# A change to a kernel

A Trainium2 kernel in raw Bass. Each change is traced through the code before it is run; then its result is given, and at the end why.

## The inputs

From the reference program:

~~~python
D_MODEL = 1024
BATCH = 1
SEQ = 512
DEPTH = 2
DEC_BATCH = 8
DEC_SEQ = 1
PAST_LEN = 4096
PAGE_SIZE = 128
N_MIXERS = 2
N_ML = (DEPTH + 1) // 2
N_GD = DEPTH // 2
N_MEM = 256
D_FF = 2816
FFN_RES = 0.5
EPS = 1e-6
ML_HEADS = 4
ML_DV = D_MODEL // ML_HEADS
ML_DQK = ML_DV // 2
ML_CHUNK = 64
ML_PROJ = 2 * ML_HEADS * ML_DQK + 2 * D_MODEL + 2 * ML_HEADS
GD_HEADS = 8
GD_DK = 128
GD_DV = D_MODEL // GD_HEADS
GD_CONV = 4
GD_CHUNK = 64
GD_QKV = 2 * GD_HEADS * GD_DK + GD_HEADS * GD_DV
GD_PROJ = GD_QKV + GD_HEADS * GD_DV + 2 * GD_HEADS
XA_HEADS = 4
XA_DH = D_MODEL // XA_HEADS
kernel_name = 'hybrid_mlstm_gdn_macaron_memory_step'
~~~

The reference program's inputs, by name, type and shape:

~~~text
x_prompt: float32 [1, 512, 1024]
x_sample: float32 [8, 1, 1024]
mem_prompt: float32 [1, 256, 1024]
cache_mem_k: float32 [2, 8, 256, 4, 256]
cache_mem_v: float32 [2, 8, 256, 4, 256]
state_mlstm_C: float32 [1, 8, 4, 128, 256]
state_mlstm_n: float32 [1, 8, 4, 128]
state_mlstm_m: float32 [1, 8, 4]
state_gdn_S: float32 [1, 8, 8, 128, 128]
state_gdn_conv: float32 [1, 8, 3, 3072]
g_ffn1: float32 [2, 1024]
ffn1_w_gate: float32 [2, 1024, 2816]
ffn1_w_up: float32 [2, 1024, 2816]
ffn1_w_down: float32 [2, 2816, 1024]
g_mix: float32 [2, 1024]
ml_w_in: float32 [1, 1024, 3080]
ml_b_i: float32 [1, 4]
ml_b_f: float32 [1, 4]
ml_g_head: float32 [1, 1024]
ml_w_out: float32 [1, 1024, 1024]
gd_w_in: float32 [1, 1024, 4112]
gd_conv_w: float32 [1, 4, 3072]
gd_a_log: float32 [1, 8]
gd_dt_bias: float32 [1, 8]
gd_g_out: float32 [1, 128]
gd_w_out: float32 [1, 1024, 1024]
g_xattn: float32 [2, 1024]
g_mem: float32 [2, 1024]
xa_w_q: float32 [2, 1024, 1024]
xa_w_k: float32 [2, 1024, 1024]
xa_w_v: float32 [2, 1024, 1024]
xa_w_o: float32 [2, 1024, 1024]
g_ffn2: float32 [2, 1024]
ffn2_w_gate: float32 [2, 1024, 2816]
ffn2_w_up: float32 [2, 1024, 2816]
ffn2_w_down: float32 [2, 2816, 1024]
g_final: float32 [1024]
~~~

## The kernel

This version passes the check below. Parts that the changes do not touch are left out, as marked.

~~~python
from contextlib import ExitStack, contextmanager
import concourse.bass as bass
from concourse import mybir
ALU = mybir.AluOpType
ACT = mybir.ActivationFunctionType
AX = mybir.AxisListType
F32 = mybir.dt.float32
F32R = mybir.dt.float32r
BF16 = mybir.dt.bfloat16
P = 128
D = 1024
KC = D // P
LP = 512
NS = 8
T = LP + NS
TH = T // 2
# ... lines 17 to 19 left out
NTG = 5
TG = T // NTG
# ... lines 22 to 24 left out
XD = D // XH
# ... lines 26 to 28 left out
EPS = 1e-6
# ... lines 30 to 33 left out
        self.eng, self.sem, self.base, self.k, self.i, self.per = eng, sem, 0, 0, None, 0
    def link(self, ins):
        self.k += 1
        ins.then_inc(self.sem, 1)
        n = self.base + self.k
        self.eng.wait_ge(self.sem, n if self.i is None else self.i * self.per + n)
# ... lines 40 to 49 left out
        self.sem, self.n, self.at = sem, len(names), {x: k + 1 for k, x in enumerate(names)}
# ... lines 51 to 55 left out
        ins.then_inc(self.sem, 1)
    def wait(self, eng, *name, r=0):
        eng.wait_ge(self.sem, r * self.n + self.at[name])
def halves(ap):
    return ap.rearrange("p (a b) -> p a b", a=2)
def program(nc, a, o):
    with ExitStack() as ctx:
        def sb(name, shape, dt=F32):
            return ctx.enter_context(nc.sbuf_tensor(name, shape, dt))
        def sem(name):
            return ctx.enter_context(nc.semaphore(name))
        x = sb("x", [P, KC, T])
        base_xg = nc.sbuf_base
        xg_hi = sb("xg_hi", [P, KC, T], F32R)
        xg_lo = sb("xg_lo", [P, KC, T], F32R)
        fg = nc.alloc_sbuf_tensor_at("fg", [P, KC, T], F32, offset=base_xg)
        base_raw = nc.sbuf_base
        raw = sb("raw", [P, 4, FH * P])
        w_hi = sb("w_hi", [P, 2, FH * P], F32R)
        w_lo = sb("w_lo", [P, 2, FH * P], F32R)
        base_R = nc.sbuf_base
        R = sb("R", [P, T])
        ssq = sb("ssq", [P, T])
        base_sq = nc.sbuf_base
        sq = sb("sq", [P, 2, T])
        base_tmp = nc.sbuf_base
        tmp = sb("tmp", [P, 3, T + 4])
        two = sb("two", [72, NS])
        two_r = sb("two_r", [72, NS], F32R)
        ident = sb("ident", [P, P])
        ones = sb("ones", [P, P])
        pick = sb("pick", [P, 80])
        rowS = sb("rowS", [P, P])
        causal = sb("causal", [P, P], BF16)
# ... lines 90 to 97 stand in the diff
        keep = sb("keep", [P, 952])
        base = nc.sbuf_base
        room = 2 * FC * T * 4
        ctx.enter_context(nc.sbuf_tensor("region", [P, room // 4], F32))
        def placed(start, room):
            at = [start]
            def put(name, shape, dt=F32):
                n = 4
                for k in shape[1:]:
                    n *= k
                t = nc.alloc_sbuf_tensor_at(name, shape, dt, offset=at[0])
                at[0] += (n + 31) // 32 * 32
                assert at[0] <= start + room, (name, at[0] - start - room)
                return t
            return put
        NP = FC
        AT_HID, AT_T = 12288, room - 2 * 4 * 4 * TH * 4
        assert AT_HID + FC * T * 4 <= AT_T
        wS = nc.alloc_sbuf_tensor_at("wS", [P, 4, 4, P], F32, offset=base)
        wq7 = nc.alloc_sbuf_tensor_at("wq7", [P, 2, 4, P], F32R, offset=base + 8192)
        hid = nc.alloc_sbuf_tensor_at("hid", [P, FC, T], F32, offset=base + AT_HID)
        hid_lo = nc.alloc_sbuf_tensor_at("hid_lo", [P, FC, T], F32R, offset=base + AT_HID)
        Bf = nc.alloc_sbuf_tensor_at("Bf", [P, KC, T], F32, offset=base + AT_HID + 4 * T * 4)
        Tf = nc.alloc_sbuf_tensor_at("Tf", [P, 4, 4, TH], F32, offset=base + AT_HID + 12 * T * 4)
        T_hi = nc.alloc_sbuf_tensor_at("T_hi", [P, 4, 4, TH], F32R, offset=base + AT_T)
        T_lo = nc.alloc_sbuf_tensor_at("T_lo", [P, 4, 4, TH], F32R, offset=base + AT_T + 4 * 4 * TH * 4)
        w2_hi = nc.alloc_sbuf_tensor_at("w2_hi", [P, KC * P], F32R, offset=base + AT_T + 3 * 4 * TH * 4)
        w2_lo = nc.alloc_sbuf_tensor_at("w2_lo", [P, KC * P], F32R, offset=base + AT_T + 7 * 4 * TH * 4)
        wraw = nc.alloc_sbuf_tensor_at("wraw", [P, 2, 4, 4, P], F32, offset=base_raw)
        wq = nc.alloc_sbuf_tensor_at("wq", [P, 7, 2, 4, P], F32R, offset=base_raw + 16384)
        snap = nc.alloc_sbuf_tensor_at("snap", [P, 2, 3, TH], F32, offset=base_tmp)
        def hid_high():
            at_t = lambda t, k: base + AT_T + t * 4 * TH * 4 + (k // 2) * 4 * 4 * TH * 4 + (k % 2) * T * 4
            at = ([base + T * 4 * k for k in range(3)] + [at_t(0, k) for k in range(4)] + [at_t(3, k) for k in range(4)]
                  + [base_keep + 400 * 4, base + 6240, base + 6240 + T * 4]
                  + [at_t(1, k) for k in range(4)] + [at_t(2, k) for k in range(4)])
            return [nc.alloc_sbuf_tensor_at(f"hid_hi{n}", [P, T], F32R, offset=p) for n, p in enumerate(at)]
        hid_hi = hid_high()
        ACC = ctx.enter_context(nc.psum_tensor("ACC", [P, 4, 512], F32))
        M = ctx.enter_context(nc.psum_tensor("M", [P, 4, 512], F32))
        w_in = [sem(f"w_in{s}") for s in range(4)]
        w_hi_done = sem("w_hi_done")
        w_split = sem("w_split")
        mm_done = sem("mm_done")
        acc_free = sem("acc_free")
        silu_done = sem("silu_done")
        q_in = [sem(f"q_in{b}") for b in range(2)]
        q_sum = sem("q_sum")
        q_high = sem("q_high")
        q_split = sem("q_split")
        q_mm = sem("q_mm")
        q_snap = sem("q_snap")
        q_post = sem("q_post")
        q_gate = sem("q_gate")
        q_hid = sem("q_hid")
        hid_hi_done = sem("hid_hi_done")
        t_b = sem("t_b")
        t_f = sem("t_f")
        t_hi = sem("t_hi")
        t_ready = sem("t_ready")
        hid_ready = sem("hid_ready")
        xg_hi_done = sem("xg_hi_done")
        xg_ready = sem("xg_ready")
        sq_done = sem("sq_done")
        ssq_added = sem("ssq_added")
# ... lines 163 to 169 stand in the diff
        ins_done = sem("ins_done")
        stored = sem("stored")
        cv_acc = sem("cv_acc")
        cv_silu = sem("cv_silu")
        VEC = ["g_ffn1:0", "g_ffn1:1", "g_mix:0", "g_mix:1", "g_xattn:0", "g_xattn:1", "g_mem:0", "g_mem:1",
               "g_ffn2:0", "g_ffn2:1", "g_final", "ml_g_head:0"]
        vec_at = {v: KC * n for n, v in enumerate(VEC)}
        def gcol(name, c):
            return cols[:, vec_at[name] + c:vec_at[name] + c + 1]
        class Phase:
            pass
        phases = []
        def phase(name, kind, units, kn, src, **more):
            p = Phase()
            p.name, p.kind, p.units, p.kn, p.src = name, kind, units, kn, src
            p.u0 = sum(q.units for q in phases)
            p.per_tile = 2 if kind == "down" else 1
            p.t0 = sum(q.units // q.per_tile for q in phases)
            p.norm = more.get("norm")
            p.gain = more.get("gain")
            p.res = more.get("res")
            p.factor = more.get("factor", 1.0)
            p.layer = more.get("layer", 0)
            p.ff = more.get("ff")
            p.rhs = more.get("rhs")
            p.n0 = more.get("n0", 0)
            phases.append(p)
            return p
        def cols_src(w):
            full = w.shape[1] // P * P
            v = w[:, 0:full].rearrange("(k p) (n c) -> n p k c", p=P, c=P)
            return lambda n: v[n] if isinstance(n, int) else v[bass.ds(n, 1)].rearrange("o p k c -> (o p) k c")
        n_norm = [0]
        n_res = [1]
# ... lines 204 to 244 left out
        GD_K = phase("gd_k", "conv", 8, KC, by4(cols_src(a["gd_w_in"][0][:, 1024:2048])), norm=n_norm[0], n0=8)
        GD_Q = phase("gd_q", "conv", 8, KC, by4(cols_src(a["gd_w_in"][0][:, 0:1024])), n0=0)
        GD_V = phase("gd_v", "conv", 8, KC, by4(cols_src(a["gd_w_in"][0][:, 2048:3072])), n0=16)
# ... lines 248 to 260 left out
        xin = put("xin", [P, TB, D])
        xin_s = put("xin_s", [NS, D])
# ... lines 263 to 269 left out
        ml_vN = put("ml_vN", [P, TB, D])
# ... lines 271 to 282 left out
        ml_v72 = nc.alloc_sbuf_tensor_at("ml_v72", [72, D], F32R, offset=base_tmp)
# ... lines 284 to 289 left out
        ml_mrow = ssq[0:1, 0:LP]
# ... lines 291 to 303 left out
        memN = nc.alloc_sbuf_tensor_at("memN", [P, MT, D], F32, offset=at_v)
        vN = nc.alloc_sbuf_tensor_at("vN", [P, MT, D], F32, offset=at_v)
        vN_hi = nc.alloc_sbuf_tensor_at("vN_hi", [P, MT, D], F32R, offset=at_mem)
        vN_lo = nc.alloc_sbuf_tensor_at("vN_lo", [P, MT, D], F32R, offset=at_mem + MT * D * 4)
        kN = nc.alloc_sbuf_tensor_at("kN", [P, MT, D], F32, offset=at_pr)
# ... lines 309 to 316 left out
        cache = put("cache", [P, RING, MT, D])
        k01 = [nc.alloc_sbuf_tensor_at(f"k01_{b}", [P, MT, D], F32, offset=base + b * KC * NMEM * 4) for b in range(2)]
# ... lines 319 to 339 left out
        k72 = nc.alloc_sbuf_tensor_at("k72", [72, D], F32R, offset=rest_g + TB * GH * P * 4)
        u72 = nc.alloc_sbuf_tensor_at("u72", [72, D], F32R, offset=at_yg)
# ... lines 342 to 379 left out
                return memg_hi, memg_lo
            return xg_hi, xg_lo
        def pe_unit(pe, ph, j, i, extra=None, apart=True):
            t = j // 2 if ph.per_tile == 2 else j
            pair, slot = t % 2, j % 2
            u = ph.u0 + j
            tau = ph.t0 + t
            hi, lo = rhs_of(ph)
            k0 = (j % 2) * FH if ph.per_tile == 2 else 0
            first, last = (j % 2 == 0, j % 2 == 1) if ph.per_tile == 2 else (True, True)
            pe.wait_ge(w_split, i * 4 + (u + 1))
            if first and not (tau < 2 and isinstance(i, int) and i == 0):
                pe.wait_ge(acc_free, i * (4 // ph.per_tile) + (tau - 1))
            sides = range(1 if ph.kind == "memkv" else 2)
            if apart and len(sides) == 2:
                order = [(k, [h]) for h in sides for k in range(ph.kn)]
            else:
                order = [(k, sides) for k in range(ph.kn)]
            for n, (k, these) in enumerate(order):
                wh = w_hi[:, slot, k * P:(k + 1) * P]
                wl = w_lo[:, slot, k * P:(k + 1) * P]
                begin, end = first and k == 0, last and k == ph.kn - 1
                if extra and n * ph.kn % len(order) == 0:
                    extra(n * ph.kn // len(order))
                for h in these:
                    if ph.kind == "memkv":
                        out, m = ACC[:, 2 * pair, 0:NMEM], slice(0, NMEM)
                    else:
                        out, m = ACC[:, 2 * pair + h, 0:TH], slice(h * TH, h * TH + TH)
                    xh = hid_hi[k0 + k][:, m] if ph.kind == "down" else hi[:, k0 + k, m]
                    xl = hid_lo[:, k0 + k, m] if ph.kind == "down" else lo[:, k0 + k, m]
                    pe.matmul(out, wh, xh, start=begin, stop=False)
                    pe.matmul(out, wh, xl, start=False, stop=False)
                    mm = pe.matmul(out, wl, xh, start=False, stop=end)
# ... lines 414 to 434 stand in the diff
                        pe.wait_ge(hid_ready, FC * ph.ff + FH * j + k + 1)
                    if (j, k) in at:
                        at[j, k]()
                    if k == 2 and j in low:
                        low[j]()
                    if 2 * k == ph.kn and j == 0 and second:
                        second()
                    if k == 5 and j in mid:
                        mid[j]()
                if j in before:
                    before[j]()
                if ph.kind == "down" and j % 2 == 0:
                    pe.wait_ge(q_post, Q.post(ph.ff, NP - 1, "12" if j == 0 else "21"))
                pe_unit(pe, ph, j, 0, extra, not (j == 0 and (r is not None or (0 in mid or (0, 4) in at) and not second) or j < 2 and ph.kind == "down"))
                if j == 0 and r is not None:
                    pe_norm_tok(pe, r)
            if before or mid or low:
                assert ph.units == 8
                for j in range(4):
                    if 4 + j in before:
                        before[4 + j]()
                    def extra(k, j=j):
                        if (4 + j, k) in at:
                            at[4 + j, k]()
                        if k == 2 and 4 + j in low:
                            low[4 + j]()
                        if k == 5 and 4 + j in mid:
                            mid[4 + j]()
                    pe_unit(pe, ph, j, 1, extra)
            elif ph.units > 4:
                with pe.Fori(1, ph.units // 4) as i:
                    for j in range(4):
                        pe_unit(pe, ph, j, i)
        def sp_phase(sp, ph, first=True, others=True, after={}):
# ... lines 469 to 501 left out
        def split_next(split, eng, ph, j):
            q = ph.next
            u = q.u0 + j - 2
            n = q.kn * P
            s = j % 2
            if split is act_split:
                eng.wait_ge(w_in[j - 2], 16 * (u // 4 + 1))
                eng.wait_ge(mm_done, u - 1)
                eng.activation(w_hi[:, s, 0:n], raw[:, j - 2, 0:n], ACT.Copy).then_inc(w_hi_done, 1)
            else:
                eng.wait_ge(w_hi_done, u + 1)
                eng.tensor_tensor(w_lo[:, s, 0:n], raw[:, j - 2, 0:n], w_hi[:, s, 0:n].bitcast(F32),
                                  ALU.subtract).then_inc(w_split, 1)
        def act_chunk(act, c, res, gain, ready):
            ready()
            to = fg if gain == "g_final" else xg_hi
            act.activation(to[:, c, :], x[:, c, :], ACT.Copy, scale=gcol(gain, c)).then_inc(xg_hi_done, 1)
            if c == 0:
                act.activation(ssq[:], x[:, c, :], ACT.Square).then_inc(sq_done, 1)
            else:
                if c > 2:
                    act.wait_ge(ssq_added, (KC - 1) * res + c - 2)
                elif res > 0:
                    act.wait_ge(ssq_added, (KC - 1) * res)
                act.activation(sq[:, c % 2, :], x[:, c, :], ACT.Square).then_inc(sq_done, 1)
        def dve_chunk(dve, c, res, gain):
            dve.wait_ge(xg_hi_done, KC * res + c + 1)
            dve.scalar_tensor_tensor(xg_lo[:, c, :], x[:, c, :], gcol(gain, c), xg_hi[:, c, :].bitcast(F32),
                                     ALU.mult, ALU.subtract).then_inc(xg_ready, 1)
        def pool_chunks(pool, res):
            for c in range(1, KC):
                pool.wait_ge(sq_done, KC * res + c + 1)
                if c > 1:
                    pool.wait_ge(ssq_added, (KC - 1) * res + c - 1)
                pool.tensor_tensor(ssq[:], ssq[:], sq[:, c % 2, :], ALU.add).then_inc(ssq_added, 1)
# ... lines 537 to 553 stand in the diff
            its = ph.units // 4
            assert not after or its == 2
            def step(i, j, last):
                if first and 4 * i + j in first:
                    first[4 * i + j]()
                split_ahead(act_split, act, ph, i, j, last)
                if ph.res is not None and (ph.kind == "out" or j % 2 == 1):
                    c = 4 * i + j if ph.kind == "out" else 2 * i + j // 2
                    if c == 0 and first_write:
                        first_write()
                    act_chunk(act, c, ph.res, ph.gain, lambda: act.wait_ge(acc_free, ph.t0 + c + 1))
                if ph.kind == "conv":
                    conv_silu(act, 8 * GD_CONV.index(ph) + 4 * i + j - 1)
                if ph.kind == "memkv":
                    act_memkv(act, ph, 4 * i + j)
                if after and 4 * i + j in after:
                    after[4 * i + j]()
            start = 0
            if ph.kind in ("proj", "projz") and its > 1 and not after:
                with act.Fori(start, its - 1) as i:
                    for j in range(4):
                        step(i, j, False)
            elif its > 1:
                for i in range(its - 1):
                    for j in range(4):
                        step(i, j, False)
            for j in range(4):
                step(its - 1, j, True)
        def act_memkv(act, ph, u):
            to = kT if ph.n0 == 0 else vT
            act.wait_ge(mm_done, ph.u0 + u + 1)
            act.wait_ge(acc_free, ph.t0 + u)
            act.activation(to[:, u, :], ACC[:, 2 * (u % 2), 0:NMEM], ACT.Copy).then_inc(acc_free, 1)
        def sqb(q):
            return (ssq if q % 2 == 0 else tmp[:, 2])[:, 0:LP]
# ... lines 589 to 600 left out
        def dve_phase(dve, own, ph, after={}, first={}):
# ... lines 602 to 610 left out
            def conv_step(i, j, last):
# ... lines 612 to 617 left out
                dve.tensor_tensor(halves(tmp[:, s, 3:3 + T]), acc_of(s), halves(R[:]), ALU.mult).then_inc(acc_free, 1)
# ... lines 619 to 632 left out
            def unit_step(i, j, last):
                if ph.kind == "conv":
# ... lines 635 to 644 left out
                if ph.res is not None:
                    c = 2 * i + t if ph.per_tile == 2 else 4 * i + t
                    y = acc_of(pair)
                    if ph.kind == "down":
                        y = halves(tmp[:, 1 + c % 2, 0:T])
                        own.link(dve.tensor_tensor(y, acc_of(pair), halves(R[:]), ALU.mult))
                    dve.scalar_tensor_tensor(halves(x[:, c, :]), y, ph.factor, halves(x[:, c, :]),
# ... lines 652 to 654 left out
                elif ph.kind == "q":
                    n = 4 * i + j
                    dve.tensor_tensor(halves(tmp[:, 2, 0:T]), acc_of(pair), halves(R[:]), ALU.mult).then_inc(acc_free, 1)
# ... lines 658 to 667 left out
                elif ph.kind in ("proj", "projz"):
# ... lines 669 to 671 left out
                    dve.tensor_tensor(dst, acc_of(pair), halves(R[:]), ALU.mult).then_inc(acc_free, 1)
# ... lines 673 to 716 left out
        def zeros72(n):
            return pick[0:72, 0:1].to_broadcast([72, n])
        su_pe = steps("su_pe", [("x", b) for b in range(TB)] + ["vec", "conv"])
        su_dve = steps("su_dve", [("x", b) for b in range(TB)] + ["xs", "conv"])
# ... lines 721 to 741 left out
        at_act = steps("at_act", ["msq", "memr", "memhi", "khi", ("kvN", 0), ("kvN", 1), "e8", ("kvN", 2), ("e", 0), ("kvN", 3),
# ... lines 743 to 778 left out
        def pe_setup(pe):
# ... lines 780 to 788 left out
            su_dve.wait(pe, "x", 0)
# ... lines 790 to 793 left out
            su_dve.wait(pe, "xs")
            su_act.wait(pe, "x", TB - 1)
        def pe_conv(pe):
            su_pool.wait(pe, "const")
            pe.wait_ge(ins_done, 16 * (len(SETUP) - NVEC))
            su_pe.done(pe.transpose(M[:, 1, 416:512], conv_in[:], ident[0:96, 0:96]), "conv")
# ... lines 800 to 803 left out
        def dve_setup(dve, own):
            def block(b):
                su_pe.wait(dve, "x", b)
                su_dve.done(dve.tensor_copy(x_to(b, 0), x_from(b, 0)), "x", b)
# ... lines 808 to 812 left out
            su_dve.done(dve.tensor_copy(x[:, :, LP:T], ACC[:, 0, 256:256 + KC * NS].rearrange("p (c t) -> p c t", t=NS)), "xs")
            first_split_dve(dve, 0)
            def squares(c):
# ... lines 816 to 818 left out
                dve.tensor_tensor(ssq[:], ssq[:], sq[:, c % 2, :], ALU.add).then_inc(ssq_added, 1)
# ... lines 820 to 828 left out
            su_pe.wait(dve, "conv")
            su_dve.done(dve.tensor_copy(convw[:], M[:, 1, 416:512]), "conv")
            su_pool.wait(dve, "const")
            own.link(dve.tensor_copy(two_r[:], two[:]))
        def act_setup(act):
# ... lines 834 to 837 left out
            su_dve.wait(act, "xs")
            su_act.wait(act, "x", TB - 1)
            def squares(c):
                if c > 2:
                    act.wait_ge(ssq_added, c - 2)
                act.activation(ssq[:] if c == 0 else sq[:, c % 2, :], x[:, c, :], ACT.Square).then_inc(sq_done, 1)
# ... lines 844 to 859 left out
        def pool_setup(pool, own):
# ... lines 861 to 864 left out
            own.link(pool.memset(ones[:], 1.0))
            own.link(pool.memset(mhalf[:], -0.5))
# ... lines 867 to 873 left out
        class Quads:
# ... lines 875 to 917 left out
            def bank(self, u, name):
                a = (ACC[:, 1], ACC[:, 0], ACC[:, 2]) if u % 2 == 0 else (M[:, 2], ACC[:, 3], M[:, 3])
                return a[{"2": 0, "1": 1, "6": 1, "7": 1, "4": 1, "5": 2, "3": 2}[name]][:, 0:TH]
            def operand(self, name, k):
                if name in "123":
                    c, m = (k if name == "1" else 4 + k), (slice(TH, T) if name == "3" else slice(0, TH))
# ... lines 924 to 1050 left out
            def act_x(self, act, gain, first):
                if first:
                    su_pool.wait(act, "const")
                    su_pe.wait(act, "conv")
# ... lines 1055 to 1061 left out
            def dve_t(self, dve, f, t):
                b11, b12, b21, b22 = [Bf[:, 4 * i:4 * i + 4, h * TH:h * TH + TH] for i in range(2) for h in range(2)]
# ... lines 1064 to 1072 left out
            def plain_bank(self, j):
                return M[:, 2:4, 0:TH] if j == 2 else acc_of(j % 2)
            def plain(self, pe, j, k, h):
                m = slice(h * TH, h * TH + TH)
# ... lines 1077 to 1082 left out
            def pe_plain(self, pe, ph, first):
# ... lines 1084 to 1087 left out
                    if k == KC - 1:
                        mm.then_inc(mm_done, 1)
                def ready(k):
                    pe.wait_ge(xg_ready, KC * r + k + 1)
                pe.wait_ge(w_split, u0 + 1)
                if first:
                    for k in range(2):
                        ready(k)
                        both(0, k)
                    pe.wait_ge(w_split, u0 + 2)
                    for k in range(2):
                        both(1, k)
                    for k in range(2, KC):
                        if k == 4:
                            pe_conv(pe)
                        ready(k)
                        for j in range(2):
                            both(j, k)
                else:
                    pe.wait_ge(acc_free, t0 - 1)
                    for k in range(KC):
                        ready(k)
                        both(0, k)
                    pe_norm_tok(pe, r)
                    pe.wait_ge(w_split, u0 + 2)
                    pe.wait_ge(acc_free, t0)
                    for h in range(2):
                        for k in range(KC):
                            mm = self.plain(pe, 1, k, h)
                    mm.then_inc(mm_done, 1)
                for j in (2, 3):
                    pe.wait_ge(w_split, u0 + j + 1)
                    if j == 3:
                        pe.wait_ge(acc_free, t0 + 2)
# ... lines 1122 to 1142 stand in the diff
                    self.third_high(act, ph, first)
                self.act_x(act, "g_ffn1:0" if first else prev.gain, first)
                for t in range(2 if first else 3):
                    self.act_t(act, ph, f, t)
                act_split(act, ph, 0, 1, 2)
                act.wait_ge(acc_free, ph.t0 + 1)
                act.activation(tmp[:, 1, 0:T], tmp[:, 0, 0:T], ACT.Silu).then_inc(silu_done, 1)
                if first:
                    self.act_t(act, ph, f, 2)
                self.high(act, ph, 2, "12")
                self.high(act, ph, 2, "4")
                self.act_t(act, ph, f, 3)
                act.wait_ge(acc_free, ph.t0 + 3)
                act.activation(tmp[:, 1, 0:T], tmp[:, 0, 0:T], ACT.Silu).then_inc(silu_done, 1)
                self.high(act, ph, 2, "57")
                self.high(act, ph, 2, "63")
            def dve_plain(self, dve, own, ph, first):
                f, r = ph.ff, ph.norm
                def gate(n):
                    dve.wait_ge(mm_done, ph.u0 + 2 * n + 1)
                    dve.tensor_tensor(halves(tmp[:, 0, 0:T]), self.plain_bank(2 * n), halves(R[:]), ALU.mult).then_inc(acc_free, 1)
                def up(n):
                    dve.wait_ge(mm_done, ph.u0 + 2 * n + 2)
                    dve.wait_ge(silu_done, FC * f + n + 1)
                    dve.tensor_tensor(halves(hid[:, n]), acc_of(1), halves(tmp[:, 1, 0:T]), ALU.mult).then_inc(acc_free, 1)
                if not first:
                    self.third_low(dve, ph)
                if first:
                    dve_mean(dve, r)
                    self.dve_t(dve, f, 0)
                    self.dve_t(dve, f, 1)
                else:
                    self.dve_t(dve, f, 0)
                    self.dve_t(dve, f, 1)
                    dve_mean(dve, r)
# ... lines 1178 to 1184 stand in the diff
                    up(0)
                    self.dve_t(dve, f, 2)
                    self.dve_t(dve, f, 3)
                    self.dve_t_low(dve, f, 0)
                    self.dve_t_low(dve, f, 1)
                else:
                    self.dve_t_low(dve, f, 1)
                    dve_split(dve, ph, 0, 1, 2)
                    up(0)
                self.total(dve, f, 2, "57")
                gate(1)
                self.total(dve, f, 2, "6")
                self.low(dve, ph, 2, "12")
                self.total(dve, f, 2, "3")
                self.dve_t_low(dve, f, 2)
                self.low(dve, ph, 2, "4")
                up(1)
                self.low(dve, ph, 2, "57")
                self.low(dve, ph, 2, "63")
                self.dve_t_low(dve, f, 3)
            def total(self, dve, f, u, name):
                self.raw_wait(dve, f, u)
                if u > 2:
                    dve.wait_ge(q_split, self.split(f, u - 1, "57" if name == "57" else "63"))
                q = lambda n: self.quarter(u, n)
                if name == "57":
                    dve.tensor_tensor(wS[:, 0:2], q("21").unsqueeze(1).to_broadcast([P, 2, 4, P]), wraw[:, u % 2, 1:3],
                                      ALU.subtract).then_inc(q_sum, 1)
                    return
                dve.wait_ge(q_sum, self.summed(f, u, "57" if name == "6" else "6"))
                a, b = {"6": (q("11"), wS[:, 0]), "3": (q("12"), wS[:, 2])}[name]
                dve.tensor_tensor(wS[:, 2 if name == "6" else 3], a, b, ALU.subtract).then_inc(q_sum, 1)
            def keep_part(self, act, ph, u, n):
                f = ph.ff
# ... lines 1219 to 1289 left out
            def c1(self, dve, f, u):
                dve.wait_ge(q_mm, self.made(f, u, "3"))
                dve.wait_ge(q_snap, self.snapped(f, u, 3))
                sums = ACC[:, 1:3, 0:TH] if u % 2 == 0 else M[:, 2:4, 0:TH]
                dve.tensor_tensor(halves(self.to(u, 0)), sums, snap[:, u % 2, 0:3:2], ALU.add).then_inc(q_post, 1)
            def c11(self, dve, f, u):
                dve.wait_ge(q_mm, self.made(f, u, "2"))
                dve.wait_ge(q_snap, self.snapped(f, u, 1))
                dve.tensor_tensor(self.to(u, 0)[:, 0:TH], self.bank(u, "2"), snap[:, u % 2, 0], ALU.add).then_inc(q_post, 1)
            def c12(self, dve, f, u):
                dve.wait_ge(q_mm, self.made(f, u, "3"))
                dve.wait_ge(q_snap, self.snapped(f, u, 3))
                dve.tensor_tensor(self.to(u, 0)[:, TH:T], self.bank(u, "3"), snap[:, u % 2, 2], ALU.add).then_inc(q_post, 1)
            def c22(self, dve, f, u):
                dve.wait_ge(q_mm, self.made(f, u, "7"))
                dve.wait_ge(q_snap, self.snapped(f, u, 2))
                dve.tensor_tensor(self.to(u, 1)[:, TH:T], self.bank(u, "7"), snap[:, u % 2, 1], ALU.add).then_inc(q_post, 1)
            def c21(self, dve, f, u):
                dve.wait_ge(q_mm, self.made(f, u, "4"))
                dve.tensor_tensor(self.to(u, 1)[:, 0:TH], self.bank(u, "4"), self.scale(u, 1)[:, 0:TH], ALU.mult).then_inc(q_post, 1)
            def to(self, u, t):
                return hid[:, u - 1 + t] if u % 2 else sq[:, t]
            def scale(self, u, t):
                return sq[:, t] if u % 2 else R[:]
# ... lines 1314 to 1316 left out
            def half2(self, dve, f, u):
                self.scaled_wait(dve, f, u, 1)
                dve.wait_ge(q_post, self.post(f, u, "22"))
                y = self.to(u, 1)[:, TH:T]
                dve.tensor_tensor(y, y, self.scale(u, 1)[:, TH:T], ALU.mult)
# ... lines 1322 to 1406 left out
        def act_mem(act, own, l, ready):
            def squares():
                ready()
                act.wait_ge(at_in, 16 * (l + 1))
                for m in range(MT):
                    ins = act.activation(memT[:].rearrange("p c m -> p (c m)")[:, m * D:(m + 1) * D], memN[:, m, :],
                                         ACT.Square, accum_out=macc[:, m:m + 1])
                at_act.done(ins, "msq")
# ... lines 1415 to 1425 left out
        def dve_mem(dve, own, l):
            def mean():
                at_act.wait(dve, "msq", r=l)
                at_dve.done(dve.tensor_scalar(macc, macc, 1.0 / D, EPS, ALU.mult, ALU.add), "ms")
# ... lines 1430 to 1439 left out
        def pool_mem(pool, l):
            at_dve.wait(pool, "ms", r=l)
            at_pool.done(pool.tensor_tensor(rm, macc, mhalf[:, 0:MT], ALU.pow), "r")
# ... lines 1443 to 1492 left out
        def pe_queries(pe, l, phs):
# ... lines 1494 to 1498 left out
            def spread(b):
# ... lines 1500 to 1503 left out
                for d in range(2):
                    mm = pe.matmul(M[:, 2 * (b % 2) + d, :], two_r[:, b:b + 1].to_broadcast([72, P]),
# ... lines 1506 to 1595 left out
        q72 = nc.alloc_sbuf_tensor_at("q72", [72, D], F32R, offset=base_sq)
# ... lines 1597 to 1648 left out
        def dve_scores(dve, own, l):
            def by_token():
                at_pe.wait(dve, "q8", r=l)
                v = lambda ap: ap.rearrange("p (a b) -> p a b", a=2)
                own.link(dve.tensor_copy(q72[:], zeros72(D)))
# ... lines 1654 to 1687 left out
        def dve_attn(dve, own, l):
# ... lines 1689 to 1696 left out
            def normed(h):
                at_act.wait(dve, "e", h, r=l)
                own.link(dve.reciprocal(rd4, den4))
                at_dve.done(dve.tensor_tensor(pr[h % 2][:], pr[h % 2][:], rd4.unsqueeze(2).to_broadcast([P, TB, NMEM]), ALU.mult), "pn", h)
# ... lines 1701 to 1741 left out
        ml_dve = steps("ml_dve", ["graw", "rows", "sb", ("kw", 0), ("kw", 1), ("kw", 2), ("kw", 3), ("dg", 0), "n", "n8", "k8"]
# ... lines 1743 to 1756 left out
        class MLstm:
# ... lines 1758 to 1807 left out
            def pe_hooks(self, pe):
                def small_rows():
# ... lines 1810 to 1817 left out
                    for h in range(MLH):
                        mm = pe.matmul(M[:, 1, 64 + 25 * h:89 + 25 * h], ident[self.g4, h:h + 1].to_broadcast([MLH, P]),
                                       self.rse[:, 0:25], start=True, stop=True)
                    ml_pe.done(mm, "small")
                def value_rows(c):
                    pe.wait_ge(acc_free, ML_V.t0 + c + 1)
                    if c == 0:
                        ml_dve.wait(pe, "sb")
# ... lines 1826 to 1841 left out
                def sample_norm():
                    ml_dve.wait(pe, "n")
                    pe.matmul(M[:, 3, 64:96], ones[:], ml_t8[:, 3, 0:32], start=True, stop=True)
                    pe.matmul(M[:, 3, 96:128], ones[:], ml_t8[:, 9, 0:32], start=True, stop=True)
# ... lines 1846 to 1860 left out
                def norm_row():
                    ml_dve.wait(pe, "k8")
                    for b in range(TB):
                        mm = pe.matmul(M[0:1, 3, :], ones[:, 0:1], ml_kw[:, b, :], start=b == 0, stop=b == TB - 1)
# ... lines 1865 to 1880 left out
                def outputs(h):
# ... lines 1882 to 1894 left out
                    for b in range(TB):
                        for t in range(b + 1):
                            at = self.off[t] + (b - t) * P
                            mm = pe.matmul(M[:, 3, b:b + 1], ml_PT[:, at:at + P], ones[:, 0:1], start=t == 0, stop=t == b)
# ... lines 1899 to 1906 left out
                def sample_sums():
                    ml_dve.wait(pe, "sq8")
                    ml_pe.done(pe.matmul(M[:, 2, 64:128], ones[:], ml_t8[:, 8, :], start=True, stop=True), "nsq8")
# ... lines 1910 to 1922 left out
            def squares(self, pe, h):
# ... lines 1924 to 1928 left out
                for b in range(TB):
                    for e in range(1 if halved else 2):
                        mm = pe.matmul(M[:, 3, 4 + b:5 + b], self.sq()[:, e * TB + b], ones[:, 0:1],
                                       start=e == 0, stop=halved or e == 1)
                ml_pe.done(mm, "nsq", h)
            def spread(self, pe, h):
                ml_pool.wait(pe, "rt", h)
                for b in range(TB):
                    r = self.by_head(self.rt, h)[:, b:b + 1]
                    mm = pe.matmul(M[:, 2, b * P:(b + 1) * P], r.to_broadcast([P, P]), ident[:], start=True, stop=True)
# ... lines 1939 to 1965 left out
            def act_hooks(self, act, own):
                g = self.g4
                def gate_logs():
# ... lines 1969 to 1972 left out
                    ml_act.done(act.activation(rw[3][g], rw[3][g], ACT.Ln, bias=ones[g, 0:1]), "lnf")
# ... lines 1974 to 1981 left out
                def maxima():
                    act.wait_ge(ml_mb_st, 16)
                    for h in range(MLH):
                        act.dma_start(ml_Mb[h], scr_m[h:h + 1, :].to_broadcast([P, LP])).then_inc(ml_mb[h], 16)
                def weights_keys():
                    ml_dve.wait(act, "sb")
# ... lines 1988 to 2080 left out
            def dve_hooks(self, dve, own):
# ... lines 2082 to 2085 left out
                def raw_rows():
                    ml_pe.wait(dve, "gates")
                    dve.tensor_tensor(v2(rw[0][g]), M[g, 2:4, 0:TH], halves(R[g]), ALU.mult)
                    ml_dve.done(dve.tensor_tensor(v2(rw[1][g]), M[32:36, 2:4, 0:TH], halves(R[32:36]), ALU.mult), "graw")
                def rows_one():
# ... lines 2091 to 2093 left out
                    own.link(dve.tensor_tensor_scan(rw[5][g, 0:LP], ones[g, 0:1].to_broadcast([MLH, LP]), rw[4][g, 0:LP], 0.0,
# ... lines 2095 to 2107 left out
                def columns():
# ... lines 2109 to 2113 left out
                    ml_dve.done(dve.tensor_tensor(self.wS.rearrange("p (b h) -> p b h", h=MLH),
                                                  self.uT.rearrange("p (b h) -> p b h", h=MLH),
                                                  self.SB[:, :, 24].unsqueeze(1).to_broadcast([P, TB, MLH]), ALU.subtract), "sb")
                def keys(b):
                    ml_act.wait(dve, "ex")
                    ml_pe.wait(dve, "kT", b)
                    ml_dve.done(dve.tensor_tensor(ml_kw[:, b].rearrange("p (h d) -> p h d", h=MLH),
                                                  M[:, 2 + b % 2].rearrange("p (h d) -> p h d", h=MLH),
                                                  self.wS[:, b * MLH:(b + 1) * MLH].unsqueeze(2).to_broadcast([P, MLH, P]),
                                                  ALU.mult), "kw", b)
                def masked(h):
# ... lines 2125 to 2127 left out
                    ml_dve.done(dve.tensor_tensor(ml_Dg, ml_Mb[h].rearrange("p (b t) -> p b t", b=TB),
                                                  causal[:].unsqueeze(1).to_broadcast([P, TB, P]), ALU.add), "dg", h)
# ... lines 2130 to 2138 left out
                def sample_norm_two():
# ... lines 2140 to 2146 left out
                    own.link(dve.tensor_scalar(t8(5), t8(5), EPS, None, ALU.mult))
                    own.link(dve.tensor_tensor(t8(1), h4(M[:, 3, 96:128]), wk, ALU.mult))
                    ml_dve.done(dve.tensor_copy(ml_n0[:], M[0:32, 3, 128:256]), "n8")
                def sample_keys():
                    ml_pe.wait(dve, "k8")
                    own.link(dve.tensor_copy(ml_k72[:], zeros72(512)))
                    for r in (0, 32):
                        ins = dve.tensor_tensor(ml_k72[r:r + NS, :].rearrange("p (h d) -> p h d", h=MLH),
                                                M[0:NS, 3, :].rearrange("p (h d) -> p h d", h=MLH),
                                                self.wkT.unsqueeze(2).to_broadcast([NS, MLH, P]), ALU.mult)
# ... lines 2157 to 2182 left out
            def means(self, dve, own, h):
# ... lines 2184 to 2191 left out
                own.link(dve.tensor_scalar(n, n, EPS, None, ALU.mult))
# ... lines 2193 to 2199 left out
            def sample_outputs(self, dve, own):
# ... lines 2201 to 2203 left out
                own.link(dve.tensor_tensor(heb(6), v8, t8(1).unsqueeze(2).to_broadcast([P, MLH, 2, NS]), ALU.mult))
                own.link(dve.tensor_tensor(heb(7), heb(7), self.SB[:, :, 0:8].unsqueeze(2).to_broadcast([P, MLH, 2, NS]), ALU.mult))
# ... lines 2206 to 2208 left out
                own.link(dve.tensor_copy(ml_v72[:], zeros72(D)))
# ... lines 2210 to 2245 left out
            def sample_scaled(self, dve, own):
# ... lines 2247 to 2250 left out
                own.link(dve.tensor_tensor(heb(0), heb(7), t8(11).unsqueeze(2).to_broadcast([P, MLH, 2, NS]), ALU.mult))
                own.link(dve.tensor_tensor(cb(0), cb(0), self.gain.unsqueeze(2).to_broadcast([P, KC, NS]), ALU.mult))
# ... lines 2253 to 2266 left out
            def pool(self, pool, own):
# ... lines 2268 to 2270 left out
                def roots(h):
                    ml_dve.wait(pool, "ms", h)
                    ml_pool.done(pool.tensor_tensor(self.by_head(self.rt, h), self.by_head(self.nk, h), mhalf[:, 0:4], ALU.pow), "rt", h)
# ... lines 2274 to 2294 left out
                ml_pool.done(pool.tensor_tensor(ml_t8[:, 11, 0:32], ml_t8[:, 10, 0:32], mhalf[:, 0:32], ALU.pow), "r8")
                roots(3)
        def pe_gates(pe, n):
            pe.wait_ge(g_split, n + 1)
            hi, lo = (gm_hi, gm_lo) if n == 0 else (gg_hi, gg_lo)
            for k in range(KC):
                for h in range(2):
                    out, m = M[:, 2 + h - n, 0:TH], slice(h * TH, h * TH + TH)
# ... lines 2303 to 2366 left out
        class Gdn:
# ... lines 2368 to 2393 left out
            def per(self, ap, c, g):
                return ap[:, c * GH + 4 * g:c * GH + 4 * g + 4].unsqueeze(2).to_broadcast([P, 4, P])
# ... lines 2396 to 2473 left out
            def pe_prepare(self, pe):
# ... lines 2475 to 2497 left out
                def small():
# ... lines 2499 to 2505 left out
                    for h in range(GH):
                        mm = pe.matmul(M[:, 0, 64 + 20 * h:84 + 20 * h], ident[g8, h:h + 1].to_broadcast([GH, P]),
                                       self.gsh[:, 0:20], start=True, stop=True)
                    gd_pe.done(mm, "small")
                def decays(c):
# ... lines 2511 to 2515 left out
                    for g in G2:
                        gd_pe.done(self.heads(g, lambda h, q: pe.matmul(M[:, g, q], ident[self.g8, h:h + 1].to_broadcast([GH, P]),
# ... lines 2518 to 2536 left out
                def sample_sums():
                    gd_act.wait(pe, "s8")
                    gd_pe.done(pe.matmul(M[:, 3, 0:P], ones[:], self.s8, start=True, stop=True), "n8")
                def sample_rows():
                    gd_dve.wait(pe, "qk8")
                    gd_pe.done(pe.matmul(M[:, 2, 0:64], ones[:], self.gs8, start=True, stop=True), "qk8")
# ... lines 2543 to 2557 left out
            def pe(self, pe):
# ... lines 2559 to 2656 left out
                def norms(c):
                    r = lambda h: self.rs[:, c * GH + h:c * GH + h + 1].to_broadcast([P, P])
# ... lines 2659 to 2728 left out
                gd_pe.done(pe.matmul(ACC[:, 2, 64:128], ones[:], self.gs8, start=True, stop=True), "fs8")
# ... lines 2730 to 2748 left out
            def act_prepare(self, act, own):
# ... lines 2750 to 2757 left out
                def decay_logs():
                    own.link(act.activation(sp_r[:], sp_r[:], ACT.Ln, bias=ones[g, 0:1]))
                    gd_act.done(act.activation(lt_r[:], lt_r[:], ACT.Ln, bias=ones[g, 0:1]), "lg")
# ... lines 2761 to 2919 left out
            def dve_prepare(self, dve, own):
# ... lines 2921 to 2926 left out
                def raw_rows():
                    gd_pe.wait(dve, "gates")
                    dve.tensor_tensor(v2(lb_r[:]), M[0:GH, 1:3, 0:TH], halves(R[0:GH]), ALU.mult)
                    gd_dve.done(dve.tensor_tensor(v2(la_r[:]), M[32:40, 1:3, 0:TH], halves(R[32:40]), ALU.mult), "graw")
                def rows():
# ... lines 2932 to 2937 left out
                    for b in range(TB):
                        dve.tensor_tensor_scan(gamr[:, b * P:(b + 1) * P], ones[g, 0:1].to_broadcast([GH, P]),
# ... lines 2940 to 2950 left out
                def key_norms():
                    gd_pe.wait(dve, "kT")
                    gd_dve.done(dve.tensor_scalar(by_chunk(self.kn), turned_sums(3), EPS, None, ALU.add), "kn")
# ... lines 2954 to 2968 left out
                def query_norms():
                    gd_pe.wait(dve, "qT")
                    gd_dve.done(dve.tensor_scalar(by_chunk(self.qn), turned_sums(2), EPS, EPS * P, ALU.add, ALU.mult), "qn")
# ... lines 2972 to 2992 left out
                def sample_conv():
                    cs = cst[:].rearrange("p n (b j) -> p n b j", j=3)
                    acc, one = [gms[:, k].rearrange("p (n b) -> p n b", b=NS) for k in range(2)]
                    cw = lambda j: convw[:, j * 24:(j + 1) * 24].unsqueeze(2).to_broadcast([P, 24, NS])
# ... lines 2997 to 3009 left out
                def substitute(j0, j1):
                    for j in range(j0, j1):
                        shape = [P, j + 1, 31 - j]
                        part = Wp[:, 0:(j + 1) * (31 - j)].rearrange("p (i t) -> p i t", t=31 - j)
                        own.link(dve.tensor_tensor(part, W[:, 0:j + 1, j:j + 1].to_broadcast(shape),
                                                   blk[:, j, j + 1:32].unsqueeze(1).to_broadcast(shape), ALU.mult))
# ... lines 3016 to 3023 left out
                def sample_norms():
                    gd_pe.wait(dve, "n8")
                    own.link(dve.tensor_scalar(self.s8, M[:, 3, 0:P], EPS, None, ALU.add))
# ... lines 3027 to 3066 left out
            def dve(self, dve, own):
# ... lines 3068 to 3177 left out
                own.link(dve.tensor_copy(u72[:], zeros72(D)))
# ... lines 3179 to 3185 left out
                gd_dve.done(dve.tensor_scalar(self.gs8, ACC[:, 2, 64:128], 1.0 / P, EPS, ALU.mult, ALU.add), "ms8")
# ... lines 3187 to 3198 left out
            def pool(self, pool, own):
# ... lines 3200 to 3213 left out
                gd_pool.done(pool.tensor_tensor(k72[:], zeros72(D), zeros72(D), ALU.mult), "kz")
# ... lines 3215 to 3238 left out
        yf = put("yf", [P, TB + 1, D])
# ... lines 3240 to 3245 left out
        def pe_final(pe):
# ... lines 3247 to 3258 left out
            for b in range(TB + 1):
                n = fi_size(b)
                mm = pe.matmul(ACC[0:n, 0, b:b + 1], ssq[:, b * P:b * P + n], ones[:, 0:1], start=True, stop=True)
            mm.then_inc(nrm_tok, 1)
            pe.wait_ge(nrm_ms, NRES + 1)
# ... lines 3264 to 3269 left out
        def act_final(act):
            act.wait_ge(nrm_pow, NRES + 1)
# ... lines 3272 to 3275 left out
        def dve_final(dve, own):
            dve.wait_ge(nrm_tok, N_NORM + 1)
            own.link(dve.memset(rfin[:], 1.0))
            own.link(dve.tensor_scalar(rfin[:, 0:TB], ACC[:, 0, 0:TB], 1.0 / D, EPS, ALU.mult, ALU.add))
            dve.tensor_scalar(rfin[0:NS, TB:TB + 1], ACC[0:NS, 0, TB:TB + 1], 1.0 / D, EPS, ALU.mult, ALU.add).then_inc(nrm_ms, 1)
            dve.wait_ge(nrm_pow, NRES + 1)
# ... lines 3282 to 3286 left out
        def pool_final(pool, res):
            for c in range(1, KC):
# ... lines 3289 to 3291 left out
                pool.tensor_tensor(ssq[:], ssq[:], sq[:, c % 2, :], ALU.add).then_inc(ssq_added, 1)
            pool.wait_ge(nrm_ms, NRES + 1)
            pool.tensor_tensor(rfin[:, 0:TB + 1], rfin[:, 0:TB + 1], mhalf[:, 0:TB + 1], ALU.pow).then_inc(nrm_pow, 1)
# ... lines 3295 to 3509 left out
_OUTS = [("y_prompt", (LP, D), (1, LP, D)), ("y_sample", (NS, D), (NS, 1, D)),
         ("mem_k", (2, NMEM, D), (2, 1, NMEM, XH, XD)), ("mem_v", (2, NMEM, D), (2, 1, NMEM, XH, XD)),
# ... lines 3512 to 3532 left out
~~~

## The check

Each version is built for the chip and then run in the instruction-level simulator with its race detector on. The run must end, and the outputs must be finite and agree with the reference within bounds. A version can fail by a data race, a semaphore race, a deadlock, NaN or inf, wrong values, a read of memory that it has not written, or a refusal by the build. The simulator fills memory that was never written with NaN and refuses most reads of bytes that still belong to an earlier tile. The race detector takes semaphore waits and drains, with what follows from them, as order. Queue order serves between TensorE's matmuls and transposes, except in the row-tile case below; on another engine it does not order a compute instruction's write after an earlier compute instruction's read, whatever the distance. It also counts as data races, when nothing orders them, two engines on one PSUM bank and 32-partition quadrant, reads included; two matmuls from different row tiles of one tiling mode into one bank and quadrant; and two Pool instructions in which different Q7 cores both read or both write the same 16 partitions, the cores being counted from each operand's start partition. A wait on an engine's compute instruction covers its earlier compute instructions. Most reads of SBUF or PSUM bytes last written under another tensor's name are refused, padding included.

## Change 1, to the kernel above

~~~diff
--- before.py
+++ after.py
@@ -90,8 +90,6 @@
         mhalf = sb("mhalf", [P, 128])
         cols = sb("cols", [P, 97])
         convw = sb("convw", [P, 96])
-        msq = sb("msq", [TG, NTG])
-        rtok = sb("rtok", [TG, NTG])
         small = sb("small", [P, 16])
         gm_raw = sb("gm_raw", [P, KC, P])
         base_keep = nc.sbuf_base
@@ -163,7 +161,6 @@
         nrm_tok = sem("nrm_tok")
         nrm_ms = sem("nrm_ms")
         nrm_pow = sem("nrm_pow")
-        nrm_bc = sem("nrm_bc")
         act_own = sem("act_own")
         dve_own = sem("dve_own")
         pool_own = sem("pool_own")
@@ -414,21 +411,15 @@
             mm.then_inc(mm_done, 1)
         def pe_norm_tok(pe, r):
             pe.wait_ge(ssq_added, (KC - 1) * (r + 1))
-            for g in range(NTG):
-                mm = pe.matmul(M[0:TG, 0, g:g + 1], ssq[:, g * TG:(g + 1) * TG], ones[:, 0:1], start=True, stop=True)
+            for h in range(2):
+                mm = pe.matmul(M[:, h, 0:TH], ones[:], ssq[:, h * TH:(h + 1) * TH], start=True, stop=True)
             mm.then_inc(nrm_tok, 1)
-        def pe_norm_bc(pe, r):
-            pe.wait_ge(nrm_pow, r + 1)
-            for g in range(NTG):
-                out = M[:, 1, g * TG:(g + 1) * TG] if g < 4 else M[:, 2, 0:TG]
-                mm = pe.transpose(out, rtok[:, g:g + 1].to_broadcast([TG, P]), ident[0:TG, 0:TG])
-            mm.then_inc(nrm_bc, 1)
         def pe_phase(pe, ph, before={}, mid={}, low={}, second=None, at={}):
             r = ph.norm
             for j in range(4):
                 def extra(k, j=j):
                     if j == 1 and k == 3 and r is not None:
-                        pe_norm_bc(pe, r)
+                        pe.wait_ge(nrm_ms, r + 1)
                     if j == 0 and r is not None:
                         pe.wait_ge(xg_ready, KC * r + k + 1)
                     if ph.kind == "down" and j < 2:
@@ -537,17 +528,15 @@
             pool_power(pool, res)
         def pool_power(pool, res):
             pool.wait_ge(nrm_ms, res + 1)
-            pool.tensor_tensor(rtok[:], msq[:], mhalf[0:TG, 0:NTG], ALU.pow).then_inc(nrm_pow, 1)
+            pool.tensor_tensor(R[:], R[:], mhalf[:, 0:1].to_broadcast([P, T]), ALU.pow).then_inc(nrm_pow, 1)
         def dve_norm(dve, own, r):
             dve_mean(dve, r)
             dve_spread(dve, own, r)
         def dve_mean(dve, r):
             dve.wait_ge(nrm_tok, r + 1)
-            dve.tensor_scalar(msq[:], M[0:TG, 0, 0:NTG], 1.0 / D, EPS, ALU.mult, ALU.add).then_inc(nrm_ms, 1)
+            dve.tensor_scalar(halves(R[:]), M[:, 0:2, 0:TH], 1.0 / D, EPS, ALU.mult, ALU.add).then_inc(nrm_ms, 1)
         def dve_spread(dve, own, r):
-            dve.wait_ge(nrm_bc, r + 1)
-            own.link(dve.tensor_copy(R[:, 0:4 * TG], M[:, 1, 0:4 * TG]))
-            own.link(dve.tensor_copy(R[:, 4 * TG:T], M[:, 2, 0:TG]))
+            dve.wait_ge(nrm_pow, r + 1)
         def acc_of(pair):
             return ACC[:, 2 * pair:2 * pair + 2, 0:TH]
         def act_phase(act, ph, after={}, first_write=None, first={}):
@@ -1122,21 +1111,10 @@
                     for h in range(2):
                         for k in range(KC):
                             if first and (j, h, k) == (2, 0, 2):
+                                su_dve.wait(pe, "conv")
                                 pe_norm_tok(pe, r)
-                            if (j, h, k) == ((2, 1, 2) if first else (2, 0, 1)):
-                                self.pe_spread(pe, r)
                             mm = self.plain(pe, j, k, h)
                     mm.then_inc(mm_done, 1)
-            def pe_spread(self, pe, r):
-                pe.wait_ge(nrm_pow, r + 1)
-                for g in range(NTG):
-                    out = M[:, 1, g * TG:(g + 1) * TG] if g < 4 else M[:, 0, P:P + TG]
-                    mm = pe.transpose(out, rtok[:, g:g + 1].to_broadcast([TG, P]), ident[0:TG, 0:TG])
-                mm.then_inc(nrm_bc, 1)
-            def dve_spread(self, dve, own, r):
-                dve.wait_ge(nrm_bc, r + 1)
-                own.link(dve.tensor_copy(R[:, 0:4 * TG], M[:, 1, 0:4 * TG]))
-                own.link(dve.tensor_copy(R[:, 4 * TG:T], M[:, 0, P:P + TG]))
             def act_plain(self, act, ph, prev):
                 f, first = ph.ff, prev is None
                 if not first:
@@ -1178,7 +1156,7 @@
                     self.dve_t(dve, f, 2)
                     self.dve_t(dve, f, 3)
                     self.dve_t_low(dve, f, 0)
-                self.dve_spread(dve, own, r)
+                dve_spread(dve, own, r)
                 gate(0)
                 if first:
                     dve_split(dve, ph, 0, 1, 2)
~~~

### Trace

**Step 1, the hunks in order.**
- Hunk 1 drops `msq` and `rtok` ([TG, NTG]); `small`, `gm_raw`, `base_keep` and `base` move down.
- Hunk 2 drops the semaphore `nrm_bc`.
- Hunk 3: `pe_norm_tok` makes two [128, 260] outputs in M0 and M1 from `ones[:]`. `pe_norm_bc` goes, and at j=1, k=3 PE waits `nrm_ms >= r+1`.
- Hunk 4: `pool_power` works in place on `R`; `dve_mean` reads `M[:, 0:2, 0:TH]` and writes `R`; `dve_spread` is one wait on `nrm_pow`.
- Hunk 5: `pe_plain` gains `su_dve.wait(pe, "conv")`; the class's `pe_spread` and `dve_spread` go.
- Hunk 6: `dve_plain` calls the global `dve_spread`.

**Step 2, space.** TG = 104 and NTG = 5, so each removed tensor held 20 bytes per partition, padded to 32. Everything later drops by 64 bytes, which preserves 32-byte alignment. Overlays are computed from `base`, `base_keep` and their neighbours, so they follow. No growth occurs. Other uses of the removed names could only lie in unprinted lines.

**Step 3, arithmetic.** T = 520, TH = 260. `ones` [128,128] as stationary and `ssq[:, 0:260]` or `[260:520]` as moving give, in every output partition, the sum over 128 partitions. Before, the same sum was made per token and transposed back. Then `1/D` times the sum plus EPS, and power -0.5: the same number in every partition of `R`. A bank holds 512 fp32 values and each output takes 260. Each matmul has `start=True`, so stale bits do not matter, and M0 and M1 are separate zero regions. Values are positive, so no NaN comes from `pow`.

**Step 4, operands.** `halves(R[:])` is [128, 2, 260], matching `M[:, 0:2, 0:TH]`. One PSUM input and an fp32 SBUF output are legal on VectorE. The Pool instruction reads only SBUF: `R` and `mhalf[:, 0:1]` broadcast to [128, 520]. All operands start at partition 0, so each Q7 core keeps its own 16 partitions. The Pool output equals its first input element for element.

**Step 5, who writes R before Pool reads it?** `dve_mean` writes all 520 columns under the name `R` and increments `nrm_ms`; Pool waits `nrm_ms >= res+1`. DVE then waits `nrm_pow >= r+1` before `gate(0)` reads `R`. For norm 0 the values are 1, 1, 1; for norm 1 they are 2, 2, 2. Each semaphore still gets one increment per norm from one engine, so `NRES + 1` in the final stage keeps its meaning.

**Step 6, can dve_mean overwrite R while an earlier reader uses it?** `R` is now written before Pool instead of after. Printed earlier readers are DVE multiplies, such as `own.link(dve.tensor_tensor(y, acc_of(pair), halves(R[:]), ALU.mult))` in `down`. The x update follows them, then ACT's squares, `ssq_added`, PE and `nrm_tok`. `dve.wait_ge(nrm_tok, r + 1)` comes at the end of that chain and covers those reads.

**Step 7, the two lost own.link waits.** They ordered `gate`'s write of `tmp[:, 0]` after older DVE reads. Now `nrm_pow` implies `nrm_ms`, hence `dve_mean` and everything before it on DVE. Between mean and spread lie, for first, `dve_t` 0 and 1; otherwise `dve_t` 2 and 3 and `dve_t_low` 0. The printed line of `dve_t` takes its inputs from `Bf`, and these deal in `Tf`, `T_hi` and `T_lo`, none of which overlays `tmp`. Their bodies are partly left out. In `dve_norm` mean and spread are adjacent, so nothing falls outside the cover; the mean touches `R` and PSUM, with the `nrm_pow` wait behind it.

**Step 8, first norm against M1.** `pe_conv` transposes into `M[:, 1, 416:512]` at k == 4, and DVE copies it to `convw`. The new M1 matmul at (2, 0, 2) would share bank and quadrants with that read. `su_dve.wait(pe, "conv")` precedes it, and the copy carries that mark, so it and all earlier DVE setup reads are done. ACT's setup reads are covered by `su_act.wait(pe, "x", TB - 1)` for the blocks.

**Step 9, does that wait hang?** DVE waits `su_pe` "conv", issued by PE during k = 4 of units 0 and 1, before (2, 0, 2). PE has by then passed `w_split >= u0 + 3` as before. `dve_mean` comes after `dve_setup` and needs `nrm_tok` afterwards. DVE's copy needs nothing that PE issues after the new wait, so no cycle closes.

**Step 10, M0 and M1 after the read in Quads.** PE no longer waits `nrm_pow`. Unit 2 goes to `M[:, 2:4]`, others to ACC, and `bank` names only ACC 0 to 3, M2 and M3. Before unit 3, PE waits `acc_free >= t0 + 2`, which counts `gate(0)` and `up(0)`, both behind `dve_mean`. The next norm's writes are therefore ordered after the read.

**Step 11, M0 and M1 in pe_phase.** With order length 16 and kn = 8, `extra` is called with k = 0..7 at n = 0, 2, ..., 14, so k = 3 occurs in unit 1. There PE waits `nrm_ms`, weaker than the old `nrm_pow`, so no new hang. Hooks after it may reuse M0 or M1; `pe_gates` with n = 1 uses M1 and M2. Old code overwrote M2 at that point too, which suggests gates run later, though the call is not printed.

**Step 12, M1 written earlier.** In `pe_phase` M1 used to be first written at j=1, k=3; now it is written at the end of unit 0. Could a hook of unit 0 or the preceding attention still have a reader on M1? The hooks' contents and call sites are left out. `pe_norm_tok` waits for all `ssq_added` when r > 0, and those sums need the previous residual phase, whose inputs come after the preceding mixer's outputs. That orders earlier mixers plausibly; a `second`, `mid[0]` or `at` hook in unit 0, or one in unit 1 before k = 3, remains unproved.

**Step 13, what the lost PE wait on nrm_pow carried.** It ordered followers of `mm_done` behind Pool. Pool's `ssq` additions are already behind `ssq_added`, which PE still waits for. Pool's read and write of `R` is waited for by DVE itself. `ssq` may be reused after `nrm_tok`, as before.

**Step 14, weighing.** No printed line gives a failure. The riskiest new access is the earlier M1 matmul; the first case is closed by `su_dve.wait(pe, "conv")`, and the `pe_phase` reuse after k = 3 by `pe.wait_ge(nrm_ms, r + 1)`. A bank conflict with an unprinted unit-0 hook is the residual risk. The forecast is that the version will pass.

Verdict before the run: it passes the check (chance of passing: 77 in 100).

### Result

The version passed the check.

## Why change 1 passed

A near version failed with a data race:

~~~text
PsumBankConflict: PSUM bank conflict (core 0): PE WRITE(M) and the earlier DVE READ(M) both use PSUM bank 5, partitions 0-31, and nothing orders them: the earlier instruction is DVE instruction #26 and engine PE is only synchronized with DVE instructions through #25.
Prior Instruction I-19308 : DVE TensorCopy wait:S[su_pe]>=6 out=[dt.float32@convw_set:[[96, 128], [1, 96]]] in=[dt.float32@M_set+928:[[2048, 128], [1, 96]]]  update:S[su_dve]++1
[cut]
~~~

From that version to this one:

~~~diff
--- before.py
+++ after.py
@@ -1112,4 +1112,5 @@
                         for k in range(KC):
                             if first and (j, h, k) == (2, 0, 2):
+                                su_dve.wait(pe, "conv")
                                 pe_norm_tok(pe, r)
                             mm = self.plain(pe, j, k, h)
~~~

The riskiest place is the first norm. `pe_norm_tok` used to write only M0; it now writes `M[:, h, 0:TH]`, so M1 too, while DVE may still be reading `M[:, 1, 416:512]` in `dve.tensor_copy(convw[:], M[:, 1, 416:512])`. Columns 0 to 259 and 416 to 511 are disjoint, but the bank and quadrants are shared. The check and the Trainium skill's PSUM page both count that as a conflict.

`su_dve.wait(pe, "conv")` waits for that copy. The near version differs by this line alone. Its message names the pair: a PE write of M on bank 5 (ACC has four banks, so this is M1) against DVE #26, the TensorCopy to `convw` from offset 928 = 512 + 416, with PE synchronized only through #25.

The old kernel's next printed write to M1 after `pe_conv` was in `pe_spread`, to columns 0 to 415 of the same bank, behind `pe.wait_ge(nrm_pow, r + 1)`. That followed `nrm_ms` from `dve_mean`, which DVE issues after the copy, and a wait on a compute instruction covers its engine's earlier compute instructions.

In later norms, `pe.wait_ge(nrm_ms, r + 1)` in `pe_phase` and `acc_free` before unit 3 in `pe_plain` order PE behind the read by `dve_mean`. `nrm_pow` orders DVE behind Pool's work on `R`.

The trace in hindsight. Step 8 decided it: it found the shared bank in the first norm and the wait that closes it. Recounted, 16 order entries against `ph.kn` = 8 do call `extra` with k = 0 to 7, `T` = 520 gives two outputs of 260 columns, and NTG * TG = 5 * 104 = 520. Step 12 left open an M1 reader from hooks around unit 0 and rested on left-out lines, as did step 7 on the bodies of `dve_t`, step 8 on ACT's setup reads, and step 11 on where `pe_gates` is called. The pass settles these doubts for the simulator's check; a chip run is not run.

To carry over. When a matmul output moves or grows into another PSUM bank, list every engine still reading any column of that bank and find the wait that puts the new write behind each one, especially where a removed wait or a later write position used to do so.
